# A change to a kernel

A Trainium2 kernel in raw Bass. Each change is traced through the code before it is run; then its result is given, and at the end why.

## The inputs

From the reference program:

~~~python
D_MODEL = 1024
BATCH = 1
SEQ = 256
DEPTH = 2
HEAD_DIM = 64
GROUP_HEADS = 4
GROUP_WIDTH = GROUP_HEADS * HEAD_DIM
N_GROUPS = 4
MIX_WIDTH = N_GROUPS * GROUP_WIDTH
ROPE_THETA = 10000.0
EPS = 1e-6
Q_BLOCK = 128
NEG = -1e30
MLA_Q_RANK = 192
MLA_KV_RANK = 128
MLA_NOPE = 64
MLA_ROPE = 32
MLA_V = 64
MLA_QK = MLA_NOPE + MLA_ROPE
SWA_KV_HEADS = 2
WINDOW = 128
MOBA_BLOCK = 256
MOBA_TOPK = 3
D_FF = 2816
CONV_WIDTH = 3
PLE_DIM = 256
SB_COLS = 3 * GROUP_WIDTH
MLA_COLS = MLA_Q_RANK + MLA_KV_RANK + MLA_ROPE
SWA_COLS = GROUP_WIDTH + 2 * SWA_KV_HEADS * HEAD_DIM
MOBA_COLS = 3 * GROUP_WIDTH
OFF_SB = 0
OFF_MLA = OFF_SB + SB_COLS
OFF_SWA = OFF_MLA + MLA_COLS
OFF_MOBA = OFF_SWA + SWA_COLS
N_IN = OFF_MOBA + MOBA_COLS
kernel_name = 'hybrid_parallel_head_groups_block'
_drawn_inputs = setup_inputs
def setup_inputs(seed: int = 0) -> dict:
    key = jax.random.key(seed)
    ks = jax.random.split(key, 32)
    f32 = jnp.float32
    def nrm(k, shape, fan_in):
        return jax.random.normal(k, shape, f32) * (fan_in ** -0.5)
    def gain(k, shape):
        return 1.0 + 0.05 * jax.random.normal(k, shape, f32)
    L = DEPTH
    return {
        'x': jax.random.normal(ks[0], (BATCH, SEQ, D_MODEL), f32),
        'p': jax.random.normal(ks[1], (DEPTH, BATCH, SEQ, PLE_DIM), f32),
        'positions': jnp.tile(jnp.arange(SEQ, dtype=jnp.int32)[None, :], (BATCH, 1)),
        'attn_norm': gain(ks[2], (L, D_MODEL)),
        'w_in': nrm(ks[3], (L, D_MODEL, N_IN), D_MODEL),
        'mla_q_norm': gain(ks[4], (L, MLA_Q_RANK)),
        'mla_w_uq': nrm(ks[5], (L, MLA_Q_RANK, GROUP_HEADS * MLA_QK), MLA_Q_RANK),
        'mla_kv_norm': gain(ks[6], (L, MLA_KV_RANK)),
        'mla_w_ukv': nrm(ks[7], (L, MLA_KV_RANK, GROUP_HEADS * (MLA_NOPE + MLA_V)), MLA_KV_RANK),
        'mla_q_gain': gain(ks[8], (L, MLA_QK)),
        'mla_k_gain': gain(ks[9], (L, MLA_QK)),
        'swa_q_gain': gain(ks[10], (L, HEAD_DIM)),
        'swa_k_gain': gain(ks[11], (L, HEAD_DIM)),
        'swa_sinks': 0.5 * jax.random.normal(ks[12], (L, GROUP_HEADS), f32),
        'moba_q_gain': gain(ks[13], (L, HEAD_DIM)),
        'moba_k_gain': gain(ks[14], (L, HEAD_DIM)),
        'group_norm': gain(ks[15], (L, MIX_WIDTH)),
        'w_o': nrm(ks[16], (L, MIX_WIDTH, D_MODEL), MIX_WIDTH * 2 * DEPTH),
        'ffn_norm': gain(ks[17], (L, D_MODEL)),
        'w_up': nrm(ks[18], (L, D_MODEL, 2 * D_FF), D_MODEL),
        'conv_w': nrm(ks[19], (L, CONV_WIDTH, 2 * D_FF), CONV_WIDTH),
        'conv_b': 0.01 * jax.random.normal(ks[20], (L, 2 * D_FF), f32),
        'w_down': nrm(ks[21], (L, D_FF, D_MODEL), D_FF * 2 * DEPTH),
        'ple_proj': nrm(ks[22], (L, PLE_DIM, D_MODEL), PLE_DIM * 2 * DEPTH),
        'ple_gate': nrm(ks[23], (L, D_MODEL, D_MODEL), D_MODEL),
    }
def setup_inputs(seed=0):
    import zlib
    import numpy as np
    out = dict(_drawn_inputs(seed))
    spreads = {}
    factors = {'mla_q_norm': 4.667,
     'mla_q_gain': 4.278,
     'mla_k_gain': 4.526,
     'swa_q_gain': 4.066,
     'swa_k_gain': 4.485,
     'swa_sinks': 64.0,
     'moba_q_gain': 4.8,
     'moba_k_gain': 4.567,
     'conv_b': 8.0}
    for name, (base, spread) in spreads.items():
        noise = np.random.default_rng([zlib.crc32(name.encode()), seed]).standard_normal(out[name].shape)
        drawn = base * np.exp(spread * noise) if base else spread * noise
        out[name] = __import__('jax').numpy.asarray(drawn.astype(out[name].dtype))
    for name, factor in factors.items():
        out[name] = (out[name] * factor).astype(out[name].dtype)
    return out
~~~

## The kernel

This version passes the check below. Parts that the changes do not touch are left out, as marked.

~~~python
from contextlib import ExitStack
import numpy as np
import concourse.bass as bass
from concourse import mybir
F32 = mybir.dt.float32
F32R = mybir.dt.float32r
BF16 = mybir.dt.bfloat16
I32 = mybir.dt.int32
ALU = mybir.AluOpType
ACT = mybir.ActivationFunctionType
AX = mybir.AxisListType
P = 128
D = 1024
SEQ = 256
DEPTH = 2
TT = SEQ // P
KT = D // P
H = 4
HD = 64
GW = H * HD
# ... lines 21 to 41 left out
RING = 3
(M_MLA_A, M_MLA_B, M_SB_Q, M_SB_K, M_SB_V, M_MOBA_Q, M_MOBA_K, M_SWA_Q, M_SWA_KV, M_MOBA_V
 ) = range(10)
WIN_PARTS = [(OFF_MLA, MLA_COLS, 0, KT // 2), (OFF_MLA, MLA_COLS, KT // 2, KT // 2),
             (OFF_SB, 256, 0, KT), (OFF_SB + 256, 256, 0, KT), (OFF_SB + 512, 256, 0, KT),
             (OFF_MOBA, 256, 0, KT), (OFF_MOBA + 256, 256, 0, KT),
             (OFF_SWA, 256, 0, KT), (OFF_SWA + 256, 256, 0, KT), (OFF_MOBA + 512, 256, 0, KT)]
WO_ROWS = [(0, 2), (2, 2), (6, 1), (7, 1), (4, 2)]
# ... lines 50 to 56 stand in the diff
U_LOOP = U_FFN + 2 + 3 * (LOOP_FROM - 1)
U_AFTER = U_LOOP + 6 * LOOPS
U_PROJ = U_AFTER
# ... lines 60 to 67 stand in the diff
COLS = ([n * w for _, w, _, n in WIN_PARTS] + [n * D for _, n in WO_ROWS]
        + [SLOT] * (U_GATE - U_FFN) + [n * D for _, n in GATE_ROWS])
assert len(COLS) == UNITS and max(COLS) == SLOT
# ... lines 71 to 77 left out
ST_L = _cols(8)
# ... lines 79 to 89 left out
ST_ALL = _at[0]
# ... lines 91 to 104 stand in the diff
    "x_done": 4, "tables": 1, "sg_landed": 16, "uq_landed": 16, "uq2_landed": 16,
# ... lines 106 to 117 left out
def build(nc, x_in, p_in, positions, w_in, w_uq, w_ukv, norm_gains, small_gains, w_o, w_up,
          conv_rows, w_down, ple_proj, ple_gate, out):
    with ExitStack() as ctx:
        def sb(name, shape, dt=F32):
            return ctx.enter_context(nc.sbuf_tensor(name, shape, dt))
        def sem(name):
            return ctx.enter_context(nc.semaphore(name))
        raw = sb("raw", [P, RING, SLOT])
        wh = sb("wh", [P, RING, SLOT], F32R)
        wl = sb("wl", [P, RING, SLOT], F32R)
        x = sb("x", [P, TT, D])
        hn = sb("hn", [P, TT, D])
        hT = sb("hT", [P, KT, SEQ])
        hT_h = sb("hT_h", [P, KT, SEQ], F32R)
        hT_l = sb("hT_l", [P, KT, SEQ], F32R)
# ... lines 133 to 174 left out
        ps = ctx.enter_context(nc.psum_tensor("ps", [P, 8, 512], F32))
# ... lines 176 to 183 left out
        tmp2 = tmp[:].rearrange("p (t n) -> p t n", t=TT)
# ... lines 185 to 190 stand in the diff
        out_landed = sem("out_landed")
        consts_made = sem("consts_made")
        rope_step, rope_arg, rope_sin = sem("rope_step"), sem("rope_arg"), sem("rope_sin")
        rope_done = sem("rope_done")
        dve_step, pool_step = sem("dve_step"), sem("pool_step")
        F = {name: sem(name) for name in PER_LAYER}
        block = ctx.enter_context(nc.Block())
        def before(layer):
            return {name: layer * count for name, count in PER_LAYER.items()}
        def quarter(i):
            half, t = divmod(i, 2)
            return t, slice(half * 512, (half + 1) * 512)
        def stat(a, n=1):
            return st[:, a:a + n]
        def per_head(ap, width):
# ... lines 206 to 213 stand in the diff
                sp.dma_start(x[:, t, :], x_in[0, t * P:(t + 1) * P, :]).then_inc(x_landed[t], 16)
            for layer in range(DEPTH):
                base = before(layer)
# ... lines 217 to 228 stand in the diff
                    return w[layer][k * P:(k + n) * P, :].rearrange("(k p) n -> p k n", p=P)
                def load_up(s, half, u, turn=0):
                    w = w_up[layer].rearrange("(k p) n -> p k n", p=P)
                    load(w[:, :, bass.ds(s * 256 + half * DFF, 256)], u, turn)
# ... lines 233 to 254 left out
            for i in range(4):
                t, c = quarter(i)
                sp.wait_ge(F["x_done"], 4 * (DEPTH - 1) + i + 1)
                sp.dma_start(out[0, t * P:(t + 1) * P, c], x[:, t, c]).then_inc(out_landed, 16)
            sp.wait_ge(out_landed, 16 * 4)
        @block.gpsimd
        def _(pool):
# ... lines 262 to 264 left out
            for j in range(HD // 2):
                freq = float(np.float32(ROPE_THETA ** (-2.0 * j / HD)))
                last = pool.memset(inv_freq[:, j:j + 1], freq)
            last.then_inc(consts_made, 1)
# ... lines 269 to 286 left out
            for layer in range(DEPTH):
# ... lines 288 to 298 stand in the diff
                                               stat(ST_X + 2, TT), ALU.add))
                    chained(mean(ST_X + 4, TT, D))
# ... lines 301 to 309 left out
                def heads_root(a, kh, rs, n):
                    m = TT * (H + kh)
                    pool.wait_ge(F["sums_ready"], base["sums_ready"] + n)
# ... lines 313 to 317 left out
                def make_tables():
                    for i, c in enumerate((S_SWAQ, S_SWAK, S_MOBAQ, S_MOBAK)):
                        def gain(a, n):
                            return sg[:, a:a + n].unsqueeze(1).broadcast_to([P, TT, n])
                        for o, table, g in (
# ... lines 323 to 325 left out
                            last = pool.tensor_tensor(o, table, g, ALU.mult)
                    last.then_inc(F["tables"], 1)
# ... lines 328 to 331 left out
                pool.wait_ge(F["sums_ready"], base["sums_ready"] + 1)
# ... lines 333 to 335 left out
                pool.wait_ge(F["sums_ready"], base["sums_ready"] + 2)
# ... lines 337 to 360 left out
        def _(act):
# ... lines 362 to 381 left out
            for layer in range(DEPTH):
                base = before(layer)
                def high(u, turn=0):
                    slot, n = u % RING, COLS[u]
                    act.wait_ge(raw_landed[slot],
                                (turn * (6 // RING) + (layer * (UNITS // RING) + u // RING + 1)) * 16)
                    act.wait_ge(w_used, turn * 6 + (layer * UNITS + u + 1))
                    act.activation(wh[:, slot, 0:n], raw[:, slot, 0:n], ACT.Copy
                                   ).then_inc(h_made, 1)
# ... lines 391 to 397 stand in the diff
                def copied(dst, src, ready, n, done, **kw):
                    if ready == "unit":
                        unit_done(act, layer, n)
                    else:
                        act.wait_ge(F[ready], base[ready] + n)
                    act.activation(dst, src, ACT.Copy, **kw).then_inc(F[done], 1)
# ... lines 404 to 427 left out
                def junk(t):
# ... lines 429 to 435 stand in the diff
                    act.wait_ge(F["xT_ready"], base["xT_ready"] + 2 * half + 1)
# ... lines 437 to 442 stand in the diff
                        act.activation(table, tmp[:, a:a + 64].rearrange("p (t n) -> p t n", t=TT),
                                       ACT.Sin).then_inc(rope_sin, 1)
                for t in range(TT):
                    copied(pr[:, 0, t, 0:MLA_COLS], ps[:, t, 0:MLA_COLS], "unit", M_MLA_B,
                           "pr_ready")
                for t in range(TT):
# ... lines 449 to 462 stand in the diff
                              ).then_inc(F["ng_landed"], 16)
                if layer + 1 < DEPTH:
                    act.wait_ge(F["hn_ready"], base["hn_ready"] + 4)
                    act.dma_start(ng[:, 0:D], norm_gains[layer + 1, 0:D].partition_broadcast(P)
# ... lines 467 to 472 left out
                act.wait_ge(F["sums_ready"], base["sums_ready"] + 1)
                act.activation(rot[:, :, 0:H * QK], mq.rearrange("p t h n -> p t (h n)"),
                               ACT.Square).then_inc(F["squared"], 1)
                act.wait_ge(F["conv_T"], base["conv_T"] + 1)
                for t in range(TT):
                    act.activation(
                        tmp[:, t * 256:(t + 1) * 256].rearrange("p (h n) -> p h n", h=H),
# ... lines 480 to 485 stand in the diff
                    act.activation(sb_e[:, c], ps[:, 4 + b, :], ACT.Abs).then_inc(F["sb_abs"], 1)
                for b in range(3):
                    c = slice(b * 512, (b + 1) * 512)
# ... lines 489 to 491 left out
                for b in range(3):
                    c = slice(b * 512, (b + 1) * 512)
# ... lines 494 to 509 stand in the diff
                    act.activation(sb_e[:, c], ps[:, 4 + b, :], ACT.Exp
                                   ).then_inc(F["sb_probs"], 1)
# ... lines 512 to 517 left out
                act.wait_ge(F["pr_ready"], base["pr_ready"] + 6)
# ... lines 519 to 524 stand in the diff
                           "moba_T", 1 + t, "mobaT_ready")
                exps(0, RS_MLA, DENS[0])
                unit_done(act, layer, M_MOBA_V)
# ... lines 528 to 533 stand in the diff
                           ps[:, 2 + t, 0:384].rearrange("p (k n) -> p k n", k=3),
# ... lines 535 to 540 stand in the diff
# ... lines 541 to 548 left out
                high(16)
                act.wait_ge(F["groups_T"], base["groups_T"] + 4)
# ... lines 551 to 557 stand in the diff
                    bank = 4 + 2 * par
                    high(u, turn)
                    high(u + 1, turn)
# ... lines 561 to 582 left out
                with act.Fori(0, LOOPS) as turn:
                    for j in range(2):
# ... lines 585 to 591 stand in the diff
                    t, c = quarter(b)
                    if b < 3:
                        act.wait_ge(F["gate_ready"], base["gate_ready"] + b + 1)
# ... lines 595 to 603 left out
        def _(pe):
            pe.sem_inc(w_used, RING)
            pe.wait_ge(consts_made, 12)
# ... lines 607 to 617 stand in the diff
                    pe.matmul(dst, a_h, b_l, start=False, stop=False, skip_group_check=True)
                    return pe.matmul(dst, a_l, b_h, start=False, stop=stop,
                                     skip_group_check=True)
                def project(u, banks, col, quarters=None):
                    slot, (_, w, k0, n) = unit(u), WIN_PARTS[u]
                    for t in range(TT):
# ... lines 624 to 642 stand in the diff
# ... lines 643 to 648 left out
                        mm.then_inc(F["xT_ready"], 1)
                def wide(u, n, k0, act_h, act_l, first, last, banks=0, name=None, turn=0,
                         split=None, order=range(4), free=None):
                    slot = unit(u, turn)
                    for i, b in enumerate(order):
# ... lines 654 to 656 left out
                        tok = slice(t * P, (t + 1) * P)
                        if split is not None:
                            pe.wait_ge(F["xT_low"], base["xT_low"] + split + max(b + 1, 2))
# ... lines 660 to 668 left out
                def scores(g, q, k, prev_mask, order=PAIRED):
                    def tile_0(heads):
                        for h in heads:
                            o = ps[:, 4, h * P:(h + 1) * P]
                            pe.matmul(o, q(h)[:, 0:P], k(h)[:, 0:P], start=(h == 0), stop=False,
                                      skip_group_check=True)
                            mm = pe.matmul(o, ident_b[:], causal[:], start=False, stop=True,
                                           skip_group_check=True)
# ... lines 677 to 720 left out
# ... lines 721 to 726 stand in the diff
# ... lines 727 to 740 left out
                for t in range(TT):
                    tok = slice(t * P, (t + 1) * P)
# ... lines 743 to 747 left out
                pe.wait_ge(F["pr_ready"], base["pr_ready"] + 2)
# ... lines 749 to 752 left out
                for b in range(2):
                    for j in range(2):
# ... lines 755 to 758 left out
                        mm = pe.matmul(o[:, 0:P], ident_b[:], above[:], start=False, stop=True,
                                       skip_group_check=True)
# ... lines 761 to 782 left out
                pe.wait_ge(F["pr_ready"], base["pr_ready"] + 4)
# ... lines 784 to 786 left out
                pe.wait_ge(F["sb_soft"], base["sb_soft"] + 3)
                for b in range(2):
# ... lines 789 to 797 left out
                    mm.then_inc(F["sb_minus"], 1)
                pe.matmul(ps[:, 6, :], neg_tri[:], sb_sp[:, 1024:1536], start=False, stop=True,
                          skip_group_check=True).then_inc(F["sb_minus"], 1)
                project(M_SWA_KV, (2, 3), 256)
                pe.wait_ge(F["sb_probs"], base["sb_probs"] + 3)
# ... lines 803 to 813 left out
                def group_T(n):
# ... lines 815 to 821 left out
                    mm.then_inc(F["groups_T"], 1)
                def project_out(n, between=None, free=None):
                    k0, m = WO_ROWS[n]
                    last = n == len(WO_ROWS) - 1
                    slot = unit(U_WO + n)
                    for b in range(4):
# ... lines 828 to 830 left out
# ... lines 831 to 840 stand in the diff
# ... lines 841 to 848 left out
                pe.wait_ge(F["pr_ready"], base["pr_ready"] + 6)
                pe.wait_ge(F["v_ready"], base["v_ready"] + 4)
# ... lines 851 to 857 stand in the diff
                pe.wait_ge(F["v_ready"], base["v_ready"] + 6)
                pe.wait_ge(F["swa_qk"], base["swa_qk"] + 1)
                for t in range(TT):
# ... lines 861 to 863 left out
# ... lines 864 to 870 stand in the diff
                       GROUPED)
# ... lines 872 to 878 stand in the diff
# ... lines 879 to 886 left out
                pe.wait_ge(F["mix_ready"], base["mix_ready"] + 4)
# ... lines 888 to 890 left out
                def up(s, par, u, turn=0, first=False):
                    for half in range(2):
                        slot = unit(u + half, turn)
# ... lines 894 to 896 left out
                        for j in range(2):
# ... lines 898 to 904 stand in the diff
                                    k == 0, k == KT - 1)
                        mm.then_inc(w_used, 1)
                def down(s, par, u, first=False, last=False, turn=0):
# ... lines 908 to 921 left out
                pe.wait_ge(F["conv_done"], base["conv_done"] + 4 * (STEPS - 1))
                wide(U_PROJ, 2, 0, pT_h, pT_l, True, True, banks=4, order=(2, 3, 0, 1),
                     free=(2, "conv_done", 4 * STEPS))
                down(STEPS - 1, 0, U_DOWN, last=True)
                x_T(x, 0, ("x_mlp", 0))
# ... lines 927 to 933 stand in the diff
# ... lines 934 to 962 left out
            def rope_tables():
# ... lines 964 to 970 left out
                last.then_inc(rope_done, 1)
                dve.wait_ge(rope_done, 1)
            for layer in range(DEPTH):
# ... lines 974 to 981 left out
                def x_low(n, bank):
                    for k in range(4):
                        half, t = divmod(k, 2)
                        o = (slice(None), slice(4 * half, 4 * half + 4), slice(t * P, (t + 1) * P))
                        dve.wait_ge(F["xT_high"], base["xT_high"] + n + k + 1)
                        tt(hT_l[o], ps[:, bank + k, :].rearrange("p (k n) -> p k n", k=4),
                           hT_h[o].bitcast(F32), ALU.subtract).then_inc(F["xT_low"], 1)
                def rotate(i, c, n):
# ... lines 990 to 993 left out
                    last = tt(r, src, gc[:, i].unsqueeze(2).broadcast_to([P, TT, n, HD]), ALU.mult)
                    for a in range(2):
                        last = tt(o[:, :, :, a * w:(a + 1) * w],
# ... lines 997 to 1000 left out
                def rotated(kh, name):
                    if kh == H:
                        tt(rot[:], rot[:], tmp2, ALU.add).then_inc(F[name], 1)
                        return
                    for t in range(TT):
                        order = [ap[:, t, 0:GW].rearrange("p (a b n) -> p b a n", a=2, b=2)
                                 for ap in (rot, tmp2)]
                        tt(pr[:, 1, t, 0:GW].rearrange("p (b a n) -> p b a n", a=2, b=2),
                           *order, ALU.add)
# ... lines 1010 to 1015 stand in the diff
# ... lines 1016 to 1027 left out
                def row_max(g, rs, order=PAIRED, sinks=None):
                    if g:
                        dve.wait_ge(F["probs_ready"], base["probs_ready"] + 8 * g)
                    for part in range(PARTS):
                        heads = part_heads(order, part)
                        def col(a):
# ... lines 1034 to 1045 left out
                        chained(tt(col(MX), col(MX), col(rs), ALU.mult))
                        chained(tt(col(MX), col(MX), sink, ALU.max))
                        ts(col(NB), col(MX), -1.0, None, ALU.mult
# ... lines 1049 to 1054 stand in the diff
                        dve.tensor_copy(pt[:, PART_COLS[part]], ps[:, PART_BANKS[part], :]
# ... lines 1056 to 1067 left out
                def group_norm(n):
                    dve.wait_ge(F["roots"], base["roots"] + 6 + n)
                    c = GROUP_ORDER[n] * GW
                    for t in range(TT):
                        last = stt(hn[:, t, c:c + GW], hn[:, t, c:c + GW],
                                   stat(ST_G + 4 * n + 2 + t),
                                   ng[:, G_GROUP + c:G_GROUP + c + GW], ALU.mult, ALU.mult)
                    last.then_inc(F["group_done"], 1)
                dve.wait_ge(F["gain_landed"], base["gain_landed"] + 16)
                norm(0)
                for half in range(2):
                    dve.wait_ge(F["xT_ready"], base["xT_ready"] + 2 * half + 2)
# ... lines 1080 to 1085 stand in the diff
                dve.wait_ge(F["sg_landed"], base["sg_landed"] + 16)
                dve.wait_ge(F["squared"], base["squared"] + 2)
                for a, c, w in ((ST_L, 0, QR), (ST_L + 2, QR, KVR), (ST_PE, QR + KVR, PE_DIM)):
                    last = dve.tensor_reduce(stat(a, 2), rot[:, :, c:c + w], AX.X, ALU.add)
                sums_made(last, 1)
                def rope32(o, src, scratch, shape):
# ... lines 1092 to 1098 left out
                    for a in range(2):
                        last = tt(two[(*at, slice(a * 16, a * 16 + 16))],
# ... lines 1101 to 1105 left out
                chained(tt(kp, pr[:, 0, :, QR + KVR:MLA_COLS],
                           sg[:, S_MLAK + NOPE:S_MLAK + QK].unsqueeze(1)
# ... lines 1108 to 1113 stand in the diff
                        v = pr[:, 0, t, c:c + w]
                        last = stt(v, v, stat(ST_L + 4 + 2 * j + t), sg[:, g:g + w], ALU.mult,
                                   ALU.mult)
                    last.then_inc(F["lat_done"], 1)
# ... lines 1118 to 1123 stand in the diff
                                  AX.X, ALU.add)
# ... lines 1125 to 1139 left out
                tt(k8, k8, sg[:, S_MLAK:S_MLAK + NOPE].unsqueeze(1).broadcast_to([P, 8, NOPE]),
                   ALU.mult)
# ... lines 1142 to 1152 stand in the diff
                rotate(2, 0, H)
# ... lines 1154 to 1159 stand in the diff
                                ).then_inc(F["group_out"], 1)
                dve.wait_ge(F["squared"], base["squared"] + 7)
                head_sums(ST_S, 2, tmp2, 4)
                keys_scaled(ST_S, 2, 5)
# ... lines 1164 to 1169 stand in the diff
                probs_out(0)
# ... lines 1171 to 1180 stand in the diff
                dve.wait_ge(F["sink_exp"], base["sink_exp"] + 1)
                chained(tt(stat(DENS[2], 8), stat(DENS[2], 8), stat(SNK, 8), ALU.add))
# ... lines 1183 to 1185 left out
                tt(pT_l[:], ps[:, 4, :].rearrange("p (k n) -> p k n", k=2), pT_h[:].bitcast(F32),
                   ALU.subtract).then_inc(F["pT_low"], 1)
                def add_to_x(name, unit, done):
                    for b in range(4):
# ... lines 1190 to 1194 left out
                        tt(x[:, t, c], x[:, t, c], ps[:, b, :], ALU.add).then_inc(F[done], 1)
# ... lines 1196 to 1202 stand in the diff
                        d = 2 - tap
                        for i in range(4):
# ... lines 1205 to 1207 left out
                            dve.wait_ge(F[before], base[before] + s * 4 + (2 * half + 2 if tap else i + 1))
# ... lines 1209 to 1213 left out
                    tt(g, g, cv[par][:, 2:4, :], ALU.mult).then_inc(F["prod"], 1)
# ... lines 1215 to 1217 left out
                for s in range(LOOP_FROM):
                    mlp(s, s % 2)
                with dve.Fori(0, LOOPS) as turn:
# ... lines 1221 to 1227 stand in the diff
                    unit_done(dve, layer, U_PROJ)
                    tt(hn[:, t, c], ps[:, 4 + b, :], hn[:, t, c], ALU.mult
                       ).then_inc(F["ple_term"], 1)
                    dve.wait_ge(F["ple_term"], base["ple_term"] + b + 1)
                    tt(x[:, t, c], x[:, t, c], hn[:, t, c], ALU.add).then_inc(F["x_done"], 1)
# ... lines 1233 to 1258 left out
~~~

## The check

Each version is built for the chip and then run in the instruction-level simulator with its race detector on. The run must end, and the outputs must be finite and agree with the reference within bounds. A version can fail by a data race, a semaphore race, a deadlock, NaN or inf, wrong values, a read of memory that it has not written, or a refusal by the build. The simulator fills memory that was never written with NaN and refuses most reads of bytes that still belong to an earlier tile.

## Change 1, to the kernel above

~~~diff
--- before.py
+++ after.py
@@ -50,7 +50,10 @@
 GATE_ROWS = [(0, 1), (1, 2), (3, 1), (4, 2), (6, 2)]
 U_WO = len(WIN_PARTS)
 U_FFN = U_WO + len(WO_ROWS)
-WHOLE = U_FFN
+WHOLE = (M_MLA_A, M_MLA_B, U_FFN - 1)
+LOWS = [0]
+for _u in range(U_FFN):
+    LOWS.append(LOWS[-1] + (_u not in WHOLE))
 STEPS = FT // 2
 LOOP_FROM = 3
 LOOPS = (STEPS - LOOP_FROM) // 2
@@ -60,8 +63,7 @@
 U_DOWN = U_PROJ + 1
 U_GATE = U_DOWN + 1
 UNITS = U_GATE + len(GATE_ROWS)
-SPLIT = UNITS - WHOLE
-assert UNITS % RING == 0 and LOOPS * 2 + LOOP_FROM == STEPS and WHOLE % RING == 0
+assert UNITS % RING == 0 and LOOPS * 2 + LOOP_FROM == STEPS
 MAGIC = 1.5 * 2.0 ** 23
 TWO_PI = [6.28125, 0.0019353071693331003, 1.0253691153482577e-11]
 SLOT = 2048
@@ -91,14 +93,14 @@
 GROUP_ORDER = [SB, MLA, MOBA, SWA]
 PER_LAYER = {
     "x_squared": 8, "roots": 10, "hn_ready": 8, "xT_ready": 12, "hT_act": 2, "hT_dve": 2,
-    "xT_high": 8, "xT_low": 8, "pr_ready": 6, "squared": 7, "sums_ready": 4, "ssk_ready": 1,
+    "xT_high": 12, "xT_low": 12, "pr_ready": 6, "squared": 7, "sums_ready": 4, "ssk_ready": 1,
     "lat_done": 2, "lat_T": 2, "cT_ready": 2, "mla_up": 2, "mla_up_ready": 4, "v_ready": 6,
     "mla_qk": 2, "mla_T": 2, "mT_ready": 4, "conv_T": 1, "conv_ready": 1, "moba_qk": 1,
     "moba_T": 2, "mobaT_ready": 2, "swa_qk": 1, "swa_T": 2, "swaT_ready": 2, "sbT_ready": 2,
     "scores_ready": 9, "half_scores": 3, "half_z": 1, "softmax_bias": 9, "sink_arg": 3,
     "sink_exp": 1, "probs_ready": 24, "probs_T": 9, "pt_ready": 9, "pv_ready": 4,
     "group_out": 4, "group_sq": 8, "group_done": 4, "sb_z": 3, "sb_abs": 3, "sb_exp": 3,
-    "sb_log": 3, "sb_soft": 3, "sb_minus": 3, "sb_probs": 3, "groups_T": 4, "mix_ready": 4,
+    "sb_log": 3, "sb_soft": 3, "sb_minus": 3, "sb_probs": 3, "groups_T": 4, "mix_ready": 4, "mix_low": 3,
     "wo_done": 3, "x_mid": 4, "tap2": 4 * STEPS, "tap1": 4 * STEPS, "conv_done": 4 * STEPS,
     "silu": STEPS, "prod": STEPS, "g_high": STEPS, "g_low": STEPS, "p_T": 1, "pT_high": 1,
     "pT_low": 1, "down_done": 3, "x_mlp": 4, "gate_ready": 3, "sigmoid": 4, "ple_term": 4,
@@ -185,6 +187,7 @@
         raw_landed = [sem(f"raw_landed{n}") for n in range(RING)]
         h_made = sem("h_made")
         l_made = sem("l_made")
+        ffn_l_made = sem("ffn_l_made")
         w_used = sem("w_used")
         x_landed = [sem(f"x_landed{t}") for t in range(TT)]
         pos_landed = sem("pos_landed")
@@ -206,8 +209,13 @@
             return ap.unsqueeze(2).broadcast_to([P, ap.shape[1], width])
         def unit_done(eng, layer, u, turn=0):
             eng.wait_ge(w_used, turn * 6 + (layer * UNITS + u + 1 + RING))
-        def split_count(layer, u):
-            return layer * SPLIT + max(u + 1 - WHOLE, 0)
+        def highs(layer, u):
+            return layer * (UNITS - len(WHOLE)) + u + 1 - len(WHOLE) if u >= U_FFN else (
+                layer * (UNITS - len(WHOLE)) + LOWS[u + 1])
+        def lows(layer, u):
+            return layer * LOWS[U_FFN] + LOWS[u + 1]
+        def ffn_lows(layer, u):
+            return layer * (UNITS - U_FFN) + (u + 1 - U_FFN)
         @block.sync
         def _(sp):
             for t in range(TT):
@@ -217,12 +225,14 @@
                 def load(src, u, turn=0):
                     slot, k = u % RING, src.shape[1]
                     before = u - RING
-                    if 0 <= before < WHOLE:
+                    if before in WHOLE:
                         sp.wait_ge(w_used, layer * UNITS + (before + 1 + RING))
-                    elif before >= WHOLE:
-                        sp.wait_ge(l_made, turn * 6 + split_count(layer, before))
+                    elif before >= U_FFN:
+                        sp.wait_ge(ffn_l_made, turn * 6 + ffn_lows(layer, before))
+                    elif before >= 0:
+                        sp.wait_ge(l_made, lows(layer, before))
                     elif layer:
-                        sp.wait_ge(l_made, split_count(layer - 1, before + UNITS))
+                        sp.wait_ge(ffn_l_made, ffn_lows(layer - 1, before + UNITS))
                     sp.dma_start(raw[:, slot, 0:COLS[u]].rearrange("p (k n) -> p k n", k=k),
                                  src).then_inc(raw_landed[slot], 16)
                 def rows(w, k, n):
@@ -288,11 +298,11 @@
                 base = before(layer)
                 def low(u, turn=0):
                     slot, n = u % RING, COLS[u]
-                    pool.wait_ge(h_made, turn * 6 + split_count(layer, u))
+                    pool.wait_ge(h_made, turn * 6 + highs(layer, u))
                     pool.wait_ge(w_used, turn * 6 + (layer * UNITS + u + 1))
                     pool.tensor_tensor(wl[:, slot, 0:n], raw[:, slot, 0:n],
                                        wh[:, slot, 0:n].bitcast(F32), ALU.subtract
-                                       ).then_inc(l_made, 1)
+                                       ).then_inc(ffn_l_made, 1)
                 def x_root(n):
                     pool.wait_ge(F["x_squared"], base["x_squared"] + 4 * n + 4)
                     chained(pool.tensor_tensor(stat(ST_X + 4, TT), stat(ST_X, TT),
@@ -391,7 +401,9 @@
                 def x_high(n, bank):
                     for k in range(4):
                         half, t = divmod(k, 2)
-                        act.wait_ge(F["xT_ready"], base["xT_ready"] + n + 4 + k + 1)
+                        act.wait_ge(F["xT_ready"], base["xT_ready"] + n + k + 1)
+                        if n == 0 and t == 1:
+                            act.wait_ge(F["hT_dve"], base["hT_dve"] + half + 1)
                         act.activation(hT_h[:, 4 * half:4 * half + 4, t * P:(t + 1) * P],
                                        ps[:, bank + k, :].rearrange("p (k n) -> p k n", k=4),
                                        ACT.Copy).then_inc(F["xT_high"], 1)
@@ -429,7 +441,7 @@
                     return lat[:, 768 + t * GW:768 + (t + 1) * GW]
                 def group_mix(n):
                     g = GROUP_ORDER[n]
-                    copied(hT[:, 2 * g:2 * g + 2, :],
+                    copied((hT if n == 3 else hT_h)[:, 2 * g:2 * g + 2, :],
                            ps[:, 7, :].rearrange("p (k n) -> p k n", k=2),
                            "groups_T", n + 1, "mix_ready")
                 for half in range(2):
@@ -437,6 +449,8 @@
                     act.activation(hT[:, 4 * half:4 * half + 4, 0:P],
                                    ps[:, 4 + 2 * half, :].rearrange("p (k n) -> p k n", k=4),
                                    ACT.Copy).then_inc(F["hT_act"], 1)
+                x_high(0, 4)
+                high(2)
                 if layer == 0:
                     act.wait_ge(rope_arg, 1)
                     for table, a in ((rope_s[:, :, 32:64], 0), (rope_c[:, :, 0:32], 64)):
@@ -449,14 +463,17 @@
                     act.wait_ge(F["pr_ready"], base["pr_ready"] + t + 1)
                     act.activation(rot[:, t, 0:MLA_COLS], pr[:, 0, t, 0:MLA_COLS], ACT.Square
                                    ).then_inc(F["squared"], 1)
+                high(3)
                 copied(qkT_sb[:, 0:2, :], ps[:, 2, :].rearrange("p (k n) -> p k n", k=2),
                        "unit", M_SB_Q, "sbT_ready", scale=HD ** -0.5)
+                high(4)
                 for t in range(TT):
                     copied(cT[:, :, t * P:(t + 1) * P],
                            ps[:, 4 + t, 0:384].rearrange("p (k n) -> p k n", k=3),
                            "lat_T", 1 + t, "cT_ready")
                 copied(qkT_sb[:, 2:4, :], ps[:, 3, :].rearrange("p (k n) -> p k n", k=2),
                        "unit", M_SB_K, "sbT_ready")
+                high(5)
                 act.dma_start(p_sb[:], p_in[layer, 0].rearrange("(t p) n -> p t n", p=P)
                               ).then_inc(F["p_landed"], 16)
                 act.dma_start(ng[:, D:3 * D], norm_gains[layer, D:3 * D].partition_broadcast(P)
@@ -480,6 +497,8 @@
                         mkv[:, t, :, 0:NOPE], ACT.Square).then_inc(F["squared"], 1)
                 for t in range(TT):
                     copied(v_sb[:, t, :], ps[:, t, 0:256], "unit", M_SB_V, "v_ready")
+                high(6)
+                high(7)
                 for b in range(3):
                     c = slice(b * 512, (b + 1) * 512)
                     act.wait_ge(F["sb_z"], base["sb_z"] + b + 1)
@@ -494,16 +513,19 @@
                     act.wait_ge(F["sb_exp"], base["sb_exp"] + b + 1)
                     act.activation(sb_e[:, c], sb_e[:, c], ACT.Ln, bias=1.0
                                    ).then_inc(F["sb_log"], 1)
+                high(8)
                 for t in range(TT):
                     copied(pr[:, 1, t, :], ps[:, 2 + t, :], "unit", M_MOBA_K, "pr_ready")
                 act.wait_ge(F["pr_ready"], base["pr_ready"] + 4)
                 act.wait_ge(F["sums_ready"], base["sums_ready"] + 2)
                 act.activation(rot[:], pr[:, 1], ACT.Square).then_inc(F["squared"], 1)
+                high(9)
                 for t in range(TT):
                     for a in range(2):
                         copied(mT[0:QK, a, :, t * P:(t + 1) * P],
                                ps[0:QK, a, :].rearrange("p (k n) -> p k n", k=H),
                                "mla_T", 1 + t, "mT_ready")
+                high(10)
                 for b in range(3):
                     c = slice(b * 512, (b + 1) * 512)
                     act.wait_ge(F["sb_minus"], base["sb_minus"] + b + 1)
@@ -519,6 +541,7 @@
                 act.activation(tmp2[:, :, 0:384], pr[:, 1, :, 0:384], ACT.Square
                                ).then_inc(F["squared"], 1)
                 group_squares(0)
+                high(11)
                 for t in range(TT):
                     copied(qkT_moba[:, :, t * P:(t + 1) * P],
                            ps[:, t, :].rearrange("p (k n) -> p k n", k=4),
@@ -528,6 +551,7 @@
                 group_mix(0)
                 for t in range(TT):
                     copied(v_moba[:, t, :], ps[:, 2 + t, 0:256], "unit", M_MOBA_V, "v_ready")
+                high(12)
                 group_squares(1)
                 for t in range(TT):
                     copied(qkT_swa[:, :, t * P:(t + 1) * P],
@@ -535,6 +559,7 @@
                            "swa_T", 1 + t, "swaT_ready")
                 exps(1, RS_MOBA, DENS[1])
                 group_mix(1)
+                high(13)
                 group_squares(2)
                 exps(2, RS_SWA, DENS[2], GROUPED)
                 act.wait_ge(F["sink_arg"], base["sink_arg"] + PARTS)
@@ -551,7 +576,7 @@
                 for i in range(4):
                     act.wait_ge(F["x_mid"], base["x_mid"] + i + 1)
                     x_square(i).then_inc(F["x_squared"], 1)
-                x_high(0, 4)
+                x_high(4, 4)
                 if layer + 1 < DEPTH:
                     load_small(layer + 1)
                 def mlp(s, par, this, u, turn=0):
@@ -585,7 +610,7 @@
                         s = LOOP_FROM + j
                         mlp(turn * 2 + s, s % 2, unit_gate(s), unit_gate(s + 1), turn)
                 high(U_GATE + 1)
-                x_high(4, 0)
+                x_high(8, 0)
                 for n in range(2, len(GATE_ROWS)):
                     high(U_GATE + n)
                 for b in range(4):
@@ -607,11 +632,13 @@
             for layer in range(DEPTH):
                 base = before(layer)
                 def unit(u, turn=0):
-                    if u < WHOLE:
+                    if u in WHOLE:
                         pe.wait_ge(raw_landed[u % RING],
                                    (layer * (UNITS // RING) + u // RING + 1) * 16)
+                    elif u < U_FFN:
+                        pe.wait_ge(l_made, lows(layer, u))
                     else:
-                        pe.wait_ge(l_made, turn * 6 + split_count(layer, u))
+                        pe.wait_ge(ffn_l_made, turn * 6 + ffn_lows(layer, u))
                     return u % RING
                 def split_product(dst, a_h, a_l, b_h, b_l, start, stop):
                     pe.matmul(dst, a_h, b_h, start=start, stop=False, skip_group_check=True)
@@ -624,19 +651,24 @@
                         if quarters is not None:
                             pe.wait_ge(F[("hT_act", "hT_dve")[t]], base[("hT_act", "hT_dve")[t]] + quarters + 1)
                         for i in range(n):
-                            mm = pe.matmul(ps[:, banks[t], col:col + w],
-                                           hT[:, k0 + i, t * P:(t + 1) * P],
-                                           raw[:, slot, i * w:(i + 1) * w], start=k0 + i == 0,
-                                           stop=k0 + i == KT - 1, skip_group_check=True)
+                            k, c, tok = k0 + i, slice(i * w, (i + 1) * w), slice(t * P, (t + 1) * P)
+                            o = ps[:, banks[t], col:col + w]
+                            if u in WHOLE:
+                                mm = pe.matmul(o, hT[:, k, tok], raw[:, slot, c], start=k == 0,
+                                               stop=k == KT - 1, skip_group_check=True)
+                            else:
+                                mm = split_product(o, hT_h[:, k, tok], hT_l[:, k, tok],
+                                                   wh[:, slot, c], wl[:, slot, c], k == 0,
+                                                   k == KT - 1)
                     mm.then_inc(w_used, 1)
                 def project_T(u, bank):
                     slot = unit(u)
                     for j in range(2):
                         for k in range(KT):
-                            c = k * 256 + j * P
-                            mm = pe.matmul(ps[:, bank, j * 256:(j + 1) * 256],
-                                           raw[:, slot, c:c + P], hT[:, k, :], start=k == 0,
-                                           stop=k == KT - 1, skip_group_check=True)
+                            c = slice(k * 256 + j * P, k * 256 + (j + 1) * P)
+                            mm = split_product(ps[:, bank, j * 256:(j + 1) * 256],
+                                               wh[:, slot, c], wl[:, slot, c], hT_h[:, k, :],
+                                               hT_l[:, k, :], k == 0, k == KT - 1)
                     mm.then_inc(w_used, 1)
                 def x_T(src, bank, ready):
                     for k in range(4):
@@ -721,6 +753,7 @@
                 project(M_MLA_A, (0, 1), 0, quarters=0)
                 project(M_MLA_B, (0, 1), 0, quarters=1)
                 pe.wait_ge(F["conv_landed"], base["conv_landed"] + 16)
+                pe.wait_ge(F["xT_low"], base["xT_low"] + 4)
                 project_T(M_SB_Q, 2)
                 for a in range(4):
                     mm = pe.transpose(ps[:, 7, a * 44:a * 44 + 44], conv_raw[:, a, :],
@@ -831,10 +864,16 @@
                         if free and b == free[0]:
                             pe.wait_ge(F[free[1]], base[free[1]] + free[2])
                         for k in range(m):
-                            c = k * D + half * 512
-                            mm = pe.matmul(ps[:, b, :], hT[:, k0 + k, t * P:(t + 1) * P],
-                                           raw[:, slot, c:c + 512], start=n == 0 and k == 0,
-                                           stop=last and k == m - 1, skip_group_check=True)
+                            c = slice(k * D + half * 512, k * D + half * 512 + 512)
+                            tok = slice(t * P, (t + 1) * P)
+                            if last:
+                                mm = pe.matmul(ps[:, b, :], hT[:, k0 + k, tok], raw[:, slot, c],
+                                               start=False, stop=k == m - 1,
+                                               skip_group_check=True)
+                            else:
+                                mm = split_product(ps[:, b, :], hT_h[:, k0 + k, tok],
+                                                   hT_l[:, k0 + k, tok], wh[:, slot, c],
+                                                   wl[:, slot, c], n == 0 and k == 0, False)
                         if last and b < 3:
                             mm.then_inc(F["wo_done"], 1)
                     mm.then_inc(w_used, 1)
@@ -851,7 +890,7 @@
                 project(M_MOBA_V, (2, 3), 0)
                 group_T(0)
                 probs_T(0)
-                pe.wait_ge(F["mix_ready"], base["mix_ready"] + 1)
+                pe.wait_ge(F["mix_low"], base["mix_low"] + 1)
                 pv(0, lambda h, k: mkv[:, k, h, NOPE:], 7)
                 pe.wait_ge(F["mobaT_ready"], base["mobaT_ready"] + 2)
                 scores(1, lambda h: head(qkT_moba, 0, h), lambda h: head(qkT_moba, 2, h), None)
@@ -864,7 +903,7 @@
                     mm.then_inc(F["swa_T"], 1)
                 project_out(0, between=(3, lambda: group_T(1)), free=(2, "swaT_ready", 2))
                 probs_T(1)
-                pe.wait_ge(F["mix_ready"], base["mix_ready"] + 2)
+                pe.wait_ge(F["mix_low"], base["mix_low"] + 2)
                 pv(1, lambda h, k: v_moba[:, k, h * HD:(h + 1) * HD], 7)
                 scores(2, lambda h: qkT_swa[(h // 2) * HD:(h // 2) * HD + HD, h % 2, :],
                        lambda h: qkT_swa[(h // 2) * HD:(h // 2) * HD + HD, 2, :], above,
@@ -872,7 +911,7 @@
                 project_out(1)
                 group_T(2)
                 probs_T(2)
-                pe.wait_ge(F["mix_ready"], base["mix_ready"] + 3)
+                pe.wait_ge(F["mix_low"], base["mix_low"] + 3)
                 pv(2, lambda h, k: v_swa[:, k, (h // 2) * HD:(h // 2 + 1) * HD], 7,
                    GROUPED)
                 project_out(2)
@@ -898,7 +937,7 @@
                             for k in range(KT):
                                 c = slice(k * 256 + j * P, k * 256 + (j + 1) * P)
                                 if first and half == 0 and j == 0 and k % 4 == 0:
-                                    pe.wait_ge(F["xT_low"], base["xT_low"] + 2 + k // 2)
+                                    pe.wait_ge(F["xT_low"], base["xT_low"] + 6 + k // 2)
                                 mm = split_product(
                                     ps[:, 4 + 2 * par + half, j * 256:(j + 1) * 256],
                                     wh[:, slot, c], wl[:, slot, c], hT_h[:, k, :], hT_l[:, k, :],
@@ -927,7 +966,7 @@
                 for n, (k, m) in enumerate(GATE_ROWS):
                     last = n == len(GATE_ROWS) - 1
                     wide(U_GATE + n, m, k, hT_h, hT_l, n == 0, last,
-                         name="gate_ready" if last else None, split=4 if n == 0 else None)
+                         name="gate_ready" if last else None, split=8 if n == 0 else None)
         @block.vector
         def _(dve):
             tt, stt, ts = dve.tensor_tensor, dve.scalar_tensor_tensor, dve.tensor_scalar
@@ -1010,6 +1049,17 @@
                     n = slice(GW, GW + kh * HD)
                     tt(pr[:, 1, :, n], rot[:, :, n], tmp2[:, :, n], ALU.add
                        ).then_inc(F[name], 1)
+                def low(u):
+                    slot, n = u % RING, COLS[u]
+                    dve.wait_ge(h_made, highs(layer, u))
+                    tt(wl[:, slot, 0:n], raw[:, slot, 0:n], wh[:, slot, 0:n].bitcast(F32),
+                       ALU.subtract).then_inc(l_made, 1)
+                def group_low(n):
+                    g = GROUP_ORDER[n]
+                    dve.wait_ge(F["mix_ready"], base["mix_ready"] + n + 1)
+                    tt(hT_l[:, 2 * g:2 * g + 2, :], ps[:, 7, :].rearrange("p (k n) -> p k n", k=2),
+                       hT_h[:, 2 * g:2 * g + 2, :].bitcast(F32), ALU.subtract
+                       ).then_inc(F["mix_low"], 1)
                 def sums_made(ins, k):
                     ins.then_inc(F["sums_ready"], 1)
                     dve.wait_ge(F["sums_ready"], base["sums_ready"] + k)
@@ -1049,6 +1099,7 @@
                            ).then_inc(F["softmax_bias"], 1)
                         tt(col(SNK), sink, col(MX), ALU.subtract).then_inc(F["sink_arg"], 1)
                 def probs_out(g):
+                    group_low(g)
                     dve.wait_ge(F["pv_ready"], base["pv_ready"] + g + 1)
                     for part in range(PARTS):
                         dve.wait_ge(F["probs_T"], base["probs_T"] + PARTS * g + part + 1)
@@ -1080,6 +1131,8 @@
                     dve.tensor_copy(hT[:, 4 * half:4 * half + 4, P:SEQ],
                                     ps[:, 5 + 2 * half, :].rearrange("p (k n) -> p k n", k=4)
                                     ).then_inc(F["hT_dve"], 1)
+                x_low(0, 4)
+                low(2)
                 if layer == 0:
                     rope_angles()
                     rope_tables()
@@ -1108,6 +1161,7 @@
                            .broadcast_to([P, TT, PE_DIM]), ALU.mult))
                 chained(rope32(kpe[:], kp, [tmp[:, 576 + 64 * a:640 + 64 * a].rearrange(
                     "p (t n) -> p t n", t=TT) for a in range(2)], [P, TT]))
+                low(3)
                 dve.wait_ge(F["roots"], base["roots"] + 2)
                 for t in range(TT):
                     for j, (c, w, g) in enumerate(((0, QR, S_QN), (QR, KVR, S_KVN))):
@@ -1118,6 +1172,8 @@
                 dve.wait_ge(F["conv_T"], base["conv_T"] + 1)
                 dve.tensor_copy(conv[:], ps[:, 7, 0:176].rearrange("p (a n) -> p a n", a=4)
                                 ).then_inc(F["conv_ready"], 1)
+                low(4)
+                low(5)
                 dve.wait_ge(F["squared"], base["squared"] + 5)
                 dve.tensor_reduce(stat(ST_M, 8),
                                   rot[:, :, 0:H * QK].rearrange("p t (h n) -> p t h n", n=QK),
@@ -1142,11 +1198,14 @@
                 tt(mk[:, :, :, NOPE:QK], kpe[:].unsqueeze(2).broadcast_to([P, TT, H, PE_DIM]),
                    rk.unsqueeze(3).broadcast_to([P, TT, H, PE_DIM]), ALU.mult
                    ).then_inc(F["mla_qk"], 1)
+                low(6)
+                low(7)
                 for b in range(3):
                     c = slice(b * 512, (b + 1) * 512)
                     dve.wait_ge(F["sb_log"], base["sb_log"] + b + 1)
                     stt(sb_sp[:, c], ps[:, 4 + b, :], 0.0, sb_e[:, c], ALU.max, ALU.add
                         ).then_inc(F["sb_soft"], 1)
+                low(8)
                 dve.wait_ge(F["squared"], base["squared"] + 6)
                 head_sums(ST_B, H, rot, 3)
                 dve.wait_ge(F["tables"], base["tables"] + 1)
@@ -1154,6 +1213,8 @@
                 keys_scaled(ST_B, H, 4)
                 chained(rotate(3, GW, H))
                 rotated(H, "moba_qk")
+                low(9)
+                low(10)
                 dve.wait_ge(F["pv_ready"], base["pv_ready"] + 1)
                 dve.tensor_copy(group_cols(hn, 0),
                                 ps[:, 7, :].rearrange("p (t n) -> p t n", t=TT)
@@ -1164,6 +1225,7 @@
                 dve.wait_ge(F["ng_landed"], base["ng_landed"] + 16)
                 group_norm(0)
                 row_max(0, RS_MLA)
+                low(11)
                 dve.wait_ge(F["moba_T"], base["moba_T"] + 2)
                 rotate(0, 0, H)
                 chained(rotate(1, GW, 2))
@@ -1171,10 +1233,12 @@
                 rotated(2, "swa_qk")
                 divided(1, 7, DENS[0], 2)
                 row_max(1, RS_MOBA)
+                low(12)
                 group_norm(1)
                 probs_out(1)
                 divided(2, 7, DENS[1], 3)
                 row_max(2, RS_SWA, GROUPED, S_SINK)
+                low(13)
                 group_norm(2)
                 probs_out(2)
                 dve.wait_ge(F["probs_ready"], base["probs_ready"] + 24)
@@ -1196,7 +1260,7 @@
                 add_to_x("wo_done", U_FFN - 1, "x_mid")
                 dve.wait_ge(F["x_squared"], base["x_squared"] + 4)
                 norm(1)
-                x_low(0, 4)
+                x_low(4, 4)
                 def mlp(s, par):
                     bank = 4 + 2 * par
                     for tap, name, before in ((1, "tap1", "tap2"), (0, "conv_done", "tap1")):
@@ -1221,7 +1285,7 @@
                     for j in range(2):
                         mlp(turn * 2 + (LOOP_FROM + j), (LOOP_FROM + j) % 2)
                 add_to_x("down_done", U_DOWN, "x_mlp")
-                x_low(4, 0)
+                x_low(8, 0)
                 for b in range(4):
                     t, c = quarter(b)
                     dve.wait_ge(F["sigmoid"], base["sigmoid"] + b + 1)
~~~

### Trace

1. Hunks in order.
- `WHOLE` becomes units 0, 1, 14; `LOWS` counts split units.
- `SPLIT` and the `WHOLE % RING` assert go.
- `xT_high` and `xT_low` rise to 12 per layer; `mix_low: 3` and semaphore `ffn_l_made` are new.
- `highs`, `lows`, `ffn_lows` replace `split_count`; `load` picks its wait among `w_used`, `l_made`, `ffn_l_made`.
- Pool `low` counts with `highs` and increments `ffn_l_made`.
- ACT: `x_high` offset and an `hT_dve` wait; `group_mix` writes `hT_h` for groups 0 to 2; `x_high(0, 4)` and `high(2)` to `high(13)` added; later calls become 4 and 8.
- PE: `unit`, `project`, `project_T`, `project_out` use split products; waits on `xT_low` and `mix_low`; FFN offset 6, gate split 8.
- DVE: `low`, `group_low`, `x_low(0, 4)`, `low(2)` to `low(13)`; later `x_low` calls 4 and 8.

2. Do the counts agree? `WIN_PARTS` has 10 units and `WO_ROWS` 5, so `U_FFN` = 15. `LOWS[2]`=0, `LOWS[3]`=1, `LOWS[14]`=12, `LOWS[15]`=12. ACT's `high` on 2..13 gives 12 increments, and unit 15 is the 13th: `highs(0, 15)` = 16 - 3 = 13. In layer 1, `highs(1, 2)` = UNITS - 3 + 1, the next increment. `lows(1, 2)` = 13. `ffn_lows(0, 15)` = 1, and a loop trip adds 6 as before. `l_made` has only DVE as incrementer, `ffn_l_made` only Pool, so no count can be met by another engine's increment.

3. Can a load overwrite raw too early? `load(3)`: before = 0, whole, waits `w_used` 4, that is 3 + one consumed unit. `load(5)`: before = 2, waits `l_made` 1; that subtraction followed ACT's copy through `h_made`, so both readers are done. `load(15)` waits `l_made` for unit 12, `load(17)` waits `w_used` for whole unit 14, and `load(18)` goes to `ffn_l_made` 1. Layer 1's `load(0)` waits for unit UNITS-3 in `ffn_l_made`. Every slot's last reader is covered.

4. DVE's `low` has no `w_used` wait, unlike Pool's. Is `wl` protected? It waits `h_made` at `highs(layer, u)`, and that `high(u)` first did `act.wait_ge(w_used, ... u + 1)`. For u = 10 this is 11, so units 0..7 are consumed and slot 1's last reader, unit 7, is finished. Pool's unit 15 waits 16, covering unit 12 written by DVE. The order is transitive. PE sees `wh` through `l_made`, which follows `h_made`.

5. First transposes, banks 4..7. ACT's `hT` copies read banks 4 and 6, DVE's 5 and 7. Could `x_high` k=1 on bank 5 collide with DVE's copy? `if n == 0 and t == 1` waits `hT_dve` half+1: 1 for bank 5, 2 for bank 7. `x_low` reads bank 4+k only after `xT_high` k+1. PE writes banks 0 and 1 meanwhile, then waits `xT_low` + 4 before `project_T(M_SB_Q, 2)` and before the conv transposes into bank 7. Neither bank sharing nor missing operands remains here.

6. Offsets: the second `x_high(4, 4)` waits `xT_ready` 5..8, the third 9..12, the same values as formerly. FFN waits `xT_low` 6 at k=0 and 8 at k=4; gates wait 8 + max(b+1, 2), up to 12. All match 12 per layer.

7. `group_mix(0)` overwrites `hT_h[:, 0:2]`. Does a projection still read it? `groups_T` 1 is raised by PE after `project(M_MOBA_V, (2, 3), 0)`, the last input unit, and the Trainium skill (TensorE page) says matmuls complete in program order. `group_low` follows `mix_ready`, so `hT_l` is safe by the same increment. Bank 7 is next written by `pv`, now behind `mix_low` n+1, which follows both readers. For group 3, `hT` is written and read by the whole unit 14, rows (4, 2), after `mix_ready` 4. Rows 0, 2, 6, 7 come from groups 0, 1, 2, 2, each behind its `mix_low`.

8. Deadlock through in-order engines, early part. `high(2)` passes on the initial 3; `low(2)` precedes `rope_angles`, so ACT's `rope_arg` wait is met. `high(3)` needs unit 0, `high(4)` unit 1. DVE's `low(3)` precedes `lat_done`, so unit 3 never waits on work behind it. `high(5)` needs unit 2 and follows the unit 3 copy; `low(5)` waits for that but stands after `lat_done` and `conv_ready`. `high(6)`, `high(7)` need units 3 and 4, whose lows are issued. PE lines 727 to 782 are mostly omitted and are not guessed at.

9. Middle. `high(8)` needs unit 5, fed by `low(5)`; DVE's `low(8)` is after `sb_soft`, so it holds back no `sb_soft`. `high(10)` needs unit 7, whose low precedes `sb_soft`. Unit 7 itself sits in omitted PE lines, but `w_used` is counted in unit order and `project(M_SWA_KV, ...)`, unit 8, stands before `pe.wait_ge(F["sb_probs"], ...)`. `high(10)` comes before the ACT exponentials, and that PE wait is not ahead of unit 7. `low(10)` then releases DVE to `pv_ready`.

10. Late part. `high(11)` needs unit 8. `high(12)` needs unit 9, already awaited by the `v_moba` copy. `low(12)` precedes `group_norm(1)`, and `high(12)` precedes `group_squares(1)`, so no ring forms. `high(13)` needs unit 10: `project_out(0)` with `group_T(1)` inside it needs `group_norm(1)`, which waits only on earlier work. `group_low(1)` waits for `group_mix(1)`, placed before `high(13)`. `low(13)` after `row_max(2)` needs `scores(2)`, which follows `pv(1)` and `mix_low` 2; that chain closes. Then `group_squares(2)` is behind `high(13)`, and `group_norm(2)` behind `low(13)`. Whether an omitted line reverses one of these is unseen.

11. Operands and values. `split_product` pairs F32R with F32R, widths 128, 256, 512; output stays in one bank. `project_out` starts only at n=0, k=0, and the final whole unit has `start=False`, so it adds. `project` starts at k=0 once per column region after the previous region has finished; `first_mm` clears bits, not data. High plus low keeps three products, the scheme FFN already used; the dropped low-by-low term is tiny. DVE reads one PSUM input plus SBUF in `group_low`, which is legal.

12. Weighing: no fault was met. The riskiest access is `group_mix` and `group_low` reusing `hT_h`/`hT_l` and bank 7 in the attention phase, closed by the `groups_T` order and `pe.wait_ge(F["mix_low"], ...)`. Residual risk lies in omitted PE lines and in any scratch alias of the split buffers there. The forecast is a pass.

Verdict before the run: it passes the check (chance of passing: 84 in 100).

### Result

The version passed the check. It also gave the right result on a Trainium2 chip.

## Why change 1 passed

A near version failed with a data race:

~~~text
PsumBankConflict: PSUM bank conflict (core 0): Activation READ(ps) and the earlier DVE READ(ps) both use PSUM bank 5, partitions 0-31, and nothing orders them: the earlier instruction is DVE instruction #5 and engine Activation is only synchronized with DVE instructions through #3.
Prior Instruction I-5046 : DVE TensorCopy wait:S[xT_ready]>=2 out=[dt.float32@hT_set+128:[[2048, 128], [256, 4], [1, 128]]] in=[dt.float32@ps_set+2560:[[4096, 128], [1, 512]]]  update:S[hT_dve]++1
[cut]
~~~

From that version to this one:

~~~diff
--- before.py
+++ after.py
@@ -403,4 +403,6 @@
                         half, t = divmod(k, 2)
                         act.wait_ge(F["xT_ready"], base["xT_ready"] + n + k + 1)
+                        if n == 0 and t == 1:
+                            act.wait_ge(F["hT_dve"], base["hT_dve"] + half + 1)
                         act.activation(hT_h[:, 4 * half:4 * half + 4, t * P:(t + 1) * P],
                                        ps[:, bank + k, :].rearrange("p (k n) -> p k n", k=4),
~~~

The riskiest spot is `x_high(0, 4)`. Banks 4 to 7 hold the first transposes. ACT copies banks 4 and 6 into `hT`, DVE copies 5 and 7, and ACT then reads all four again for `hT_h`. For k = 1 and 3 (banks 5 and 7) its only other wait is on `xT_ready`, which PE raises and DVE's copy merely consumes, so it says nothing about that copy being finished.

The line that keeps it right is `act.wait_ge(F["hT_dve"], base["hT_dve"] + half + 1)` under `if n == 0 and t == 1`: count 1 for bank 5, count 2 for bank 7.

The near version lacks these two lines. Its message names an Activation read and DVE's TensorCopy I-5046 on bank 5, with `wait:S[xT_ready]>=2` and `update:S[hT_dve]++1`, the very semaphore now awaited. The Activation instruction is not printed; it is likely `x_high` at k = 1. Bank 7 without the wait was not run to a message.

The rule comes from the message and the PSUM page alike: two engines may not use one bank and quadrant unordered, reads against reads included. Afterwards `x_low` is ordered behind ACT by `xT_high`.

The trace in hindsight. The forecast was right. Step 5 decided it: it asked whether `x_high` could meet DVE's copy on bank 5 and closed that with `hT_dve` at 1 and 2, which the near run confirms. Recounted: `LOWS[14]` and `LOWS[15]` are 12, `highs(0, 15)` is 13, `lows(1, 2)` is 13, and the last `xT_low` wait is 12. Step 12 ranked the reuse of `hT_h`, `hT_l` and bank 7 in attention as riskier, though the near version broke in step 5's place. Steps 8 to 10 rested partly on left-out PE lines, and step 12 left open a scratch alias of the split buffers; the pass settles both for the simulator, and the chip run gave the right result.

To carry over. When a change adds a second reader of a PSUM bank and quadrant on another engine, look for a wait on the first reader's own completion; a wait on the producer that both readers share does not order them, and two unordered reads of one bank and quadrant by different engines still conflict.
